# A change to a kernel

A Trainium2 kernel in Tile. Each change is traced through the code before it is run; then its result is given, and at the end why.

## The inputs

From the reference program:

~~~python
D_MODEL = 1024
BATCH = 1
SEQ = 256
DEPTH = 2
HEAD_DIM = 64
N_MIXERS = 4
GROUP_WIDTH = D_MODEL // N_MIXERS
N_HEADS = GROUP_WIDTH // HEAD_DIM
ROPE_THETA = 10000.0
EPS = 1e-6
Q_BLOCK = 128
NEG_INF = -1e30
NSA_CMP_LEN = 32
NSA_CMP_STRIDE = 16
NSA_SLC_LEN = 64
NSA_TOP_N = 16
NSA_WINDOW = 512
NSA_FORCED_LOCAL = 2
DIFF_HALF = HEAD_DIM // 2
MLSTM_CHUNK = 64
MLSTM_CONV = 4
DILATED_PATTERNS = ((128, 1), (512, 4), (2048, 16))
DILATED_PAD = 2048
D_FF = ((8 * D_MODEL + 3 * 256 - 1) // (3 * 256)) * 256
IN_SPLITS = (
    GROUP_WIDTH,
    HEAD_DIM, HEAD_DIM,
    HEAD_DIM, HEAD_DIM,
    HEAD_DIM, HEAD_DIM,
    3 * N_HEADS,
    GROUP_WIDTH, GROUP_WIDTH, GROUP_WIDTH,
    GROUP_WIDTH, GROUP_WIDTH,
    N_HEADS, N_HEADS, GROUP_WIDTH,
    GROUP_WIDTH, GROUP_WIDTH, GROUP_WIDTH,
)
D_IN = sum(IN_SPLITS)
kernel_name = 'hybrid_nsa_diff_mlstm_dilated_trunk'
_drawn_inputs = setup_inputs
def setup_inputs(seed: int = 0) -> dict:
    key = jax.random.key(seed)
    k = jax.random.split(key, 20)
    f32 = jnp.float32
    def normal(kk, shape, scale):
        return jax.random.normal(kk, shape, f32) * scale
    def gain(kk, shape):
        return 1.0 + 0.02 * jax.random.normal(kk, shape, f32)
    forget_bias = jnp.linspace(3.0, 6.0, N_HEADS, dtype=f32)
    mlstm_gate_b = jnp.stack([normal(k[10], (DEPTH, N_HEADS), 0.1),
                              forget_bias + normal(k[11], (DEPTH, N_HEADS), 0.1)], axis=1)
    return {
        'x': normal(k[0], (BATCH, SEQ, D_MODEL), 1.0),
        'norm_mix': gain(k[1], (DEPTH, D_MODEL)),
        'w_in': normal(k[2], (DEPTH, D_MODEL, D_IN), D_MODEL ** -0.5),
        'nsa_cmp_pos': normal(k[3], (DEPTH, 2, NSA_CMP_LEN, HEAD_DIM), 0.1),
        'nsa_cmp_w': normal(k[4], (DEPTH, 2, NSA_CMP_LEN * HEAD_DIM, HEAD_DIM), (NSA_CMP_LEN * HEAD_DIM) ** -0.5),
        'diff_lambda': normal(k[5], (DEPTH, 4, DIFF_HALF), 0.1),
        'diff_norm': gain(k[6], (DEPTH, HEAD_DIM)),
        'mlstm_conv_w': normal(k[7], (DEPTH, MLSTM_CONV, GROUP_WIDTH), MLSTM_CONV ** -0.5),
        'mlstm_conv_b': normal(k[8], (DEPTH, GROUP_WIDTH), 0.02),
        'mlstm_wq': normal(k[9], (DEPTH, N_HEADS, HEAD_DIM, HEAD_DIM), HEAD_DIM ** -0.5),
        'mlstm_wk': normal(k[12], (DEPTH, N_HEADS, HEAD_DIM, HEAD_DIM), HEAD_DIM ** -0.5),
        'mlstm_gate_b': mlstm_gate_b,
        'mlstm_norm': gain(k[13], (DEPTH, GROUP_WIDTH)),
        'w_out': normal(k[14], (DEPTH, D_MODEL, D_MODEL), D_MODEL ** -0.5),
        'norm_ffn': gain(k[15], (DEPTH, D_MODEL)),
        'w_gate': normal(k[16], (DEPTH, D_MODEL, D_FF), D_MODEL ** -0.5),
        'w_up': normal(k[17], (DEPTH, D_MODEL, D_FF), D_MODEL ** -0.5),
        'w_down': normal(k[18], (DEPTH, D_FF, D_MODEL), D_FF ** -0.5),
        'norm_final': gain(k[19], (D_MODEL,)),
    }
def setup_inputs(seed=0):
    import zlib
    import numpy as np
    out = dict(_drawn_inputs(seed))
    spreads = {}
    factors = {'diff_norm': 4.89,
     'mlstm_conv_b': 4.437,
     'mlstm_norm': 7.387,
     'norm_ffn': 2.781,
     'norm_final': 7.98,
     'nsa_cmp_pos': 3.115}
    for name, (base, spread) in spreads.items():
        noise = np.random.default_rng([zlib.crc32(name.encode()), seed]).standard_normal(out[name].shape)
        drawn = base * np.exp(spread * noise) if base else spread * noise
        out[name] = jnp.asarray(drawn.astype(out[name].dtype))
    for name, factor in factors.items():
        out[name] = (out[name] * factor).astype(out[name].dtype)
    return out
~~~

## The kernel

This version passes the check below. Parts that the changes do not touch are left out, as marked.

~~~python
import math
from contextlib import ExitStack
import numpy as np
import concourse.bass as bass
import concourse.tile as tile
from concourse import mybir
from concourse._compat import with_exitstack
F32 = mybir.dt.float32
F32R = mybir.dt.float32r
BF = mybir.dt.bfloat16
AF = mybir.ActivationFunctionType
OP = mybir.AluOpType
AX = mybir.AxisListType
PSUM = bass.MemoryType.PSUM
P = 128
SEQ = 256
D = 1024
NH = 4
HD = 64
KB = D // P
D_IN = 2964
D_FF = 2816
# ... lines 23 to 28 stand in the diff
            ag=(640, 12), bq=(652, 256), bk=(908, 256), bv=(1164, 256), cu=(1420, 256), cv=(1676, 256),
            ci=(1932, 4), cf=(1936, 4), co=(1940, 256), dq=(2196, 256), dk=(2452, 256), dv=(2708, 256))
_ORDER = ['aq', 'ks', 'kw', 'kc', 'vc', 'vs', 'vw', 'ag', 'ci', 'cf', 'cu', 'cv', 'co',
          'bq', 'bk', 'dq', 'dk', 'bv', 'dv']
COL = {}
_c = 0
for _n in _ORDER:
    COL[_n] = _c
    _c += _SRC[_n][1]
CHUNKS = [(c, min(512, D_IN - c)) for c in range(0, D_IN, 512)]
FSEG = [(0, 256)] + [(256 + 512 * i, 512) for i in range(5)]
GORD = [0, 2, 1, 3]
_KC = dict(cos64=128, sin64=128, cos32=64, sin32=64, mdiag=128, moff=128, cadd=30, c01=30, bdk=2, bd60=4, sel=64)
KOFF = {}
_c = 0
for _n, _w in _KC.items():
    KOFF[_n] = _c
    _c += _w
KCOLS = _c
_KB = dict(ident=128, causal=256, mdil=256, causalT=128)
BOFF = {}
_c = 0
for _n, _w in _KB.items():
    BOFF[_n] = _c
# ... lines 53 to 60 stand in the diff
    par = ctx.enter_context(tc.tile_pool(name="par", bufs=2))
    wp = ctx.enter_context(tc.tile_pool(name="wp", bufs=2))
    work = ctx.enter_context(tc.tile_pool(name="work", bufs=1))
    sm = ctx.enter_context(tc.tile_pool(name="sm", bufs=2))
    ps = ctx.enter_context(tc.tile_pool(name="ps", bufs=1, space=PSUM))
    def mmbank(name):
        return ps.tile([P, 512], F32, name=name, tag="mm", bufs=4)
    def aux(name):
        return ps.tile([P, 512], F32, name=name, tag="aux", bufs=3)
    def pvbank(name):
        return ps.tile([P, 512], F32, name=name, tag="pv", bufs=1)
    xs = const.tile([P, 2, D], F32, name="xs")
# ... lines 73 to 81 stand in the diff
        return kbt[:, BOFF[n]:BOFF[n] + _KB[n]]
    bigp = ctx.enter_context(tc.tile_pool(name="bigp", bufs=1))
    cur = {}
    slot = [0]
    def t4():
# ... lines 87 to 94 stand in the diff
        return work.tile([P, NH, HD], F32, name=name, tag="w256", bufs=4)
    def halves(name):
        return [work.tile([P, 2, SEQ], F32R, name=name + str(i), tag="aT", bufs=12) for i in range(2)]
    nhalf = const.tile([P, 8], F32, name="nhalf")
    V.memset(nhalf, -0.5)
    uT = const.tile([P, 2, 260], F32, name="uT")
    G.memset(uT[:, :, 0:3], 0.0)
    v1c = const.tile([P, 2, NH, HD + 1], F32, name="v1c")
    v1d = const.tile([P, 2, NH, HD + 1], F32, name="v1d")
    for v in (v1c, v1d):
        G.memset(v[:, :, :, HD:HD + 1], 1.0)
# ... lines 106 to 132 stand in the diff
        V.tensor_tensor(out=lp, in0=d['lamv'][:, 0:4:2, :], in1=d['lamv'][:, 1:4:2, :], op=OP.mult)
        V.tensor_reduce(out=ls, in_=lp, op=OP.add, axis=AX.X)
        le = par.tile([P, 2], F32, name="le")
        S.activation(le, ls, AF.Exp)
        d['nlam'] = par.tile([P, 1], F32, name="nlam")
        V.scalar_tensor_tensor(out=d['nlam'], in0=le[:, 1:2], scalar=-lam_init, in1=le[:, 0:1],
                               op0=OP.add, op1=OP.subtract)
        d['subg'] = par.tile([P, HD], F32, name="subg")
        V.tensor_scalar(d['subg'], d['dnorm'], 1.0 - lam_init, None, op0=OP.mult)
        d['hgh'] = par.tile([P, 256], F32, name="hgh")
        V.tensor_scalar(d['hgh'], d['mnorm'], 0.5, None, op0=OP.mult)
        return d
    def weight_unit(src):
        n = src.shape[-1]
# ... lines 147 to 155 stand in the diff
        T.matmul(acc, xh, wl, start=False, stop=False)
        T.matmul(acc, xl, wh, start=False, stop=last)
    def rstd_of(ms, shape, name):
        e = sm.tile([P] + shape, F32, name=name + "e")
        r = sm.tile([P] + shape, F32, name=name)
        n = 1
        for s in shape:
            n *= s
        G.tensor_scalar(e, ms, EPS, None, op0=OP.add)
        nh = nhalf[:, :n]
        if len(shape) == 2:
# ... lines 167 to 194 stand in the diff
        t2 = w512("rope2")[:, :n * w].rearrange("p (n w) -> p n w", n=n)
        eng.tensor_tensor(out=dst, in0=zsrc, in1=c[:, None, :].to_broadcast([P, n, w]), op=OP.mult)
        eng.tensor_tensor(out=t2[:, :, 0:hd], in0=zsrc[:, :, hd:w],
# ... lines 198 to 204 stand in the diff
        def zc(n, t, w):
            return z[:, t, COL[n]:COL[n] + w]
# ... lines 207 to 215 stand in the diff
        pv5 = pc.rearrange("p (m a q r) -> p m q a r", m=2, a=16, q=8, r=2)
        for half in range(2):
            q = slice(64 * half, 64 * half + 64)
            S.activation(ext[q, :, :, 0:16], pv5[q, :, :, :, half], AF.Copy)
        py = aux("yT")
        yv = py[:, 0:36].rearrange("p (m n) -> p m n", m=2)
        for m in range(2):
            cw = t4().rearrange("p (q n) -> p q n", q=8)
            G.dma_start(cw, cmpw[l, :, m])
            for p in range(8):
                T.matmul(yv[:, m, :], cw[:, p, :], ext[:, m, p, :], start=(p == 0), stop=(p == 7))
        ys = work.tile([P, 2, 18], F32, name="ys")
        S.activation(ys, yv, AF.Copy)
        rk = work.tile([P, NCMP], F32, name="rk")
        rv = work.tile([P, NH, NCMP], F32, name="rv")
        for half in range(2):
            q = slice(64 * half, 64 * half + 64)
            V.tensor_tensor(out=rk[q], in0=ys[q, 0, half:half + 15],
                            in1=ys[q, 0, 16 + half:17 + half].to_broadcast([64, NCMP]), op=OP.add)
# ... lines 235 to 240 left out
        V.tensor_tensor(out=kcb, in0=pk[:, None, 0:NCMP].to_broadcast([P, 2, NCMP]), in1=kc('bdk')[:, :, None].to_broadcast([P, 2, NCMP]), op=OP.mult)
        vcb = work.tile([60, NH, HD], F32, name="vcb")
        V.tensor_tensor(out=vcb, in0=heads(pk[0:60, 256:512], 4), in1=kc('bd60', 60)[:, :, None].to_broadcast([60, NH, HD]),
                        op=OP.mult)
# ... lines 245 to 249 left out
        S.activation(q0, heads(pq, 2), AF.Copy, scale=0.125)
# ... lines 251 to 257 left out
        V.tensor_scalar(gs, gs, 0.5, 0.5, op0=OP.mult, op1=OP.add)
        def m4(n):
            return kc(n).rearrange("p (t n) -> p t n", t=2)
        cs = work.tile([P, 2, NH, NCMP], F32, name="cs")
        nm = sm.tile([P, 2, NH], F32, name="cnm")
        pcv = pcs[:, 0:120].rearrange("p (t h n) -> p t h n", t=2, h=4)
        for t in range(2):
            V.tensor_tensor(out=cs[:, t], in0=pcv[:, t], in1=m4('cadd')[:, t, None, :].to_broadcast([P, NH, NCMP]),
                            op=OP.add)
        V.tensor_reduce(out=nm, in_=cs, op=OP.max, axis=AX.X)
        V.tensor_tensor(out=cs, in0=cs, in1=nm[:, :, :, None].to_broadcast([P, 2, NH, NCMP]), op=OP.subtract)
        S.activation(cs, cs, AF.Exp)
        for t in range(2):
            V.tensor_tensor(out=cs[:, t], in0=cs[:, t], in1=m4('c01')[:, t, None, :].to_broadcast([P, NH, NCMP]),
                            op=OP.mult)
        zz = sm.tile([P, 2, NH], F32, name="czz")
        V.tensor_reduce(out=zz, in_=cs, op=OP.add, axis=AX.X)
        V.tensor_scalar(zz, zz, 1e-30, None, op0=OP.max)
        V.reciprocal(out=zz, in_=zz)
        V.tensor_tensor(out=zz, in0=zz, in1=gs[:, :, 0:4], op=OP.mult)
        V.tensor_tensor(out=cs, in0=cs, in1=zz[:, :, :, None].to_broadcast([P, 2, NH, NCMP]), op=OP.mult)
        pct = aux("csT")
        for t in range(2):
            T.transpose(pct[0:60, t * P:(t + 1) * P], cs[:, t].rearrange("p h n -> p (h n)"), ident)
        cT = work.tile([60, SEQ], F32, name="cT")
        S.activation(cT, pct[0:60, 0:SEQ], AF.Copy)
        pco = aux("ocmp")
# ... lines 285 to 311 stand in the diff
                    if t == 1 or b == 0:
# ... lines 313 to 320 stand in the diff
                    for m in range(2):
                        S.activation(pm[:, b, m, 0:ns * P].rearrange("p (s k) -> p s k", s=ns), s4[:, m], AF.Exp,
                                     bias=nma[:, h, m:m + 1], accum_out=zs[:, h, m:m + 1])
                pT = t4().rearrange("p (b m s k) -> p b m s k", b=2, m=2, s=2)
                for s in range(ns):
                    pt = aux("pTa")
                    for b in range(2):
                        for m in range(2):
                            i = 2 * b + m
                            T.transpose(pt[:, i * P:(i + 1) * P], pm[:, b, m, s * P:(s + 1) * P], ident)
                    p5 = pt.rearrange("p (b m k) -> p b m k", b=2, m=2)
                    if s == 0:
                        S.activation(pT[:, :, :, s, :], p5, AF.Copy)
                    else:
                        V.tensor_copy(pT[:, :, :, s, :], p5)
                for b in range(2):
                    h = 2 * b + r
                    for m, vn in enumerate(('vs', 'vw')):
                        for s in range(ns):
# ... lines 340 to 349 left out
    def mixer_c(l, z, d, o):
        ci = COL['ci']
        gt = sm.tile([P, 2, 8], F32, name="gt")
        V.tensor_tensor(out=gt, in0=z[:, :, ci:ci + 8], in1=d['gateb'][:, None, :].to_broadcast([P, 2, 8]), op=OP.add)
        fa = sm.tile([P, 2, NH], F32, name="fa")
        S.activation(fa, gt[:, :, 4:8], AF.Abs)
        S.activation(fa, fa, AF.Exp, scale=-1.0)
        w = sm.tile([P, 2, NH], F32, name="lw")
        V.tensor_scalar(w, fa, 2.0, None, op0=OP.add)
        V.reciprocal(out=w, in_=w)
        V.tensor_tensor(out=w, in0=w, in1=fa, op=OP.mult)
        w2 = sm.tile([P, 2, NH], F32, name="lw2")
        V.tensor_tensor(out=w2, in0=w, in1=w, op=OP.mult)
        pl = sm.tile([P, 2, NH], F32, name="lpl")
        V.tensor_scalar(pl, w2, 1.0 / 15.0, None, op0=OP.mult)
        for c in (13.0, 11.0, 9.0, 7.0, 5.0, 3.0):
            V.scalar_tensor_tensor(out=pl, in0=pl, scalar=1.0 / c, in1=w2, op0=OP.add, op1=OP.mult)
        V.scalar_tensor_tensor(out=pl, in0=pl, scalar=1.0, in1=w, op0=OP.add, op1=OP.mult)
        lf = sm.tile([P, 2, NH], F32, name="lf")
        V.tensor_scalar(lf, gt[:, :, 4:8], 0.0, None, op0=OP.min)
        V.scalar_tensor_tensor(out=lf, in0=pl, scalar=-2.0, in1=lf, op0=OP.mult, op1=OP.add)
        pg = aux("gT")
        for t in range(2):
            T.transpose(pg[0:4, t * P:(t + 1) * P], lf[:, t, :], ident)
            T.transpose(pg[0:4, 256 + t * P:256 + (t + 1) * P], gt[:, t, 0:4], ident)
        rF, rG, rM = (w256("rows").rearrange("p a b -> p (a b)")[0:4] for _ in range(3))
        V.tensor_tensor_scan(out=rF, data0=ones4, data1=pg[0:4, 0:256], initial=0.0, op0=OP.mult, op1=OP.add)
# ... lines 377 to 383 stand in the diff
        for a in (nmh, nml):
            V.tensor_copy(a[:, 256:384], a[:, 128:256].bitcast(F32))
        pb = aux("gB")
        for t in range(2):
            T.transpose(pb[:, t * 8:t * 8 + 4], rG[:, t * P:(t + 1) * P], ident[0:4, 0:4])
            T.transpose(pb[:, t * 8 + 4:t * 8 + 8], rF[:, t * P:(t + 1) * P], ident[0:4, 0:4])
        gm = sm.tile([P, 2, 8], F32, name="gm")
        V.tensor_copy(gm, pb[:, 0:16].rearrange("p (t n) -> p t n", t=2))
        emt = sm.tile([P, 2, NH], F32, name="emt")
        S.activation(emt, gm[:, :, 4:8], AF.Exp, scale=-1.0)
        cu = COL['cu']
        pu = aux("uTp")
        for t in range(2):
            for b in range(2):
                T.transpose(pu[:, b * SEQ + t * P:b * SEQ + (t + 1) * P], z[:, t, cu + b * P:cu + (b + 1) * P], ident)
        S.activation(uT[:, :, 3:259], heads(pu, 2), AF.Copy)
        uc = q512("uc")
        cw = d['conv']
        for b in range(2):
            V.tensor_scalar(uc[:, b], uT[:, b, 3:259], cw[:, b, 3:4], cw[:, b, 4:5], op0=OP.mult, op1=OP.add)
            for j in (2, 1, 0):
                V.scalar_tensor_tensor(out=uc[:, b], in0=uT[:, b, j:j + 256], scalar=cw[:, b, j:j + 1], in1=uc[:, b],
                                       op0=OP.mult, op1=OP.add)
        th = q512("th")
        S.activation(th, uc, AF.Tanh, scale=0.5)
        V.scalar_tensor_tensor(out=uc, in0=th, scalar=1.0, in1=uc, op0=OP.add, op1=OP.mult)
        qk = []
        for i, sc in enumerate((1.0, 0.25 * 0.125)):
            pq = aux("qkc")
            for b in range(2):
                T.matmul(pq[:, b * SEQ:(b + 1) * SEQ], d['wqk'][:, i, b, :], uc[:, b], start=True, stop=True)
            a = q512("qkc")
            S.activation(a, heads(pq, 2), AF.Copy, scale=sc)
            qk.append(a)
        qT, kT = qk
        em = []
        for r in range(2):
            q = slice(64 * r, 64 * r + 64)
            er = heads(t4()[:, 0:768], 2)
            em.append(er)
# ... lines 424 to 431 stand in the diff
                S.activation(er[:, b, 256:384], pe[:, 256:384], AF.Exp, bias=gm[:, 1, h:h + 1])
            for st in range(2):
                n = 256 if st == 0 else 128
                pS = aux("sC")
                for b in range(2):
                    T.matmul(pS[:, b * n:(b + 1) * n], kT[q, b, st * P:(st + 1) * P], qT[q, b, 256 - n:256],
                             start=True, stop=True)
                e = er[:, :, (0 if st == 0 else 256):(256 if st == 0 else 384)]
                V.tensor_tensor(out=e, in0=heads(pS[:, 0:2 * n], 2), in1=e, op=OP.mult)
        cv = COL['cv']
        for t in range(2):
            G.tensor_copy(v1c[:, t, :, 0:HD], heads(z[:, t, cv:cv + 256], 4))
        og = q512("og")
        S.activation(og, z[:, :, COL['co']:COL['co'] + 256], AF.Tanh, scale=0.5)
        V.scalar_tensor_tensor(out=og, in0=og, scalar=1.0, in1=d['hgh'][:, None, :].to_broadcast([P, 2, 256]),
                               op0=OP.add, op1=OP.mult)
        for t in range(2):
            po = pvbank("oc")
            for h in range(NH):
                dst = po[:, h * 65:(h + 1) * 65]
# ... lines 452 to 457 left out
            p4 = heads(po[:, 0:260], 4)
# ... lines 459 to 464 left out
            sq = w256("hsq")
            S.activation(sq, hh, AF.Square, scale=0.125)
            ms = sm.tile([P, NH], F32, name="hms")
# ... lines 468 to 472 left out
    def qk_T(z, col, n, hd, scale, tag, eng):
# ... lines 474 to 481 left out
        qT = q512("qT" + tag)
        kT = q512("kT" + tag)
        S.activation(qT, heads(pq, 2), AF.Copy, scale=scale)
        V.tensor_copy(kT.rearrange("p b t -> p (b t)"), pk)
        return qT, kT
    def mixer_b(l, z, d, o):
        qT, kT = qk_T(z, COL['bq'], 16, 16, 32.0 ** -0.5, "b", G)
        for t in range(2):
            n = P * (t + 1)
            am = heads(t4(), 4)
            for i in range(2):
# ... lines 493 to 495 left out
                for c in range(2):
# ... lines 497 to 499 left out
                    sc = heads(bank[:, 0:2 * n], 2)
# ... lines 501 to 504 left out
                    for b in range(2):
                        S.activation(pmb[:, c, b, 0:n], sc[:, b], AF.Exp, bias=nmb[:, c, b:b + 1],
                                     accum_out=zb[:, c, b:b + 1])
# ... lines 508 to 514 left out
            for s in range(t + 1):
                pt = aux("aT")
# ... lines 517 to 524 left out
            p4 = heads(po[:, 0:256], 4)
            sq = w256("bsq")
# ... lines 527 to 529 left out
            ms = sm.tile([P, NH], F32, name="bms")
# ... lines 531 to 534 left out
    def mixer_d(l, z, d, o):
        qT, kT = qk_T(z, COL['dq'], 8, 32, 0.125, "d", G)
        for t in range(2):
            G.tensor_copy(v1d[:, t, :, 0:HD], heads(z[:, t, COL['dv']:COL['dv'] + 256], 4))
        for t in range(2):
# ... lines 540 to 542 left out
            for r in range(2):
                q = slice(64 * r, 64 * r + 64)
                bank = aux("sd")
                sc = heads(bank[:, 0:2 * n], 2)
                for b in range(2):
                    T.matmul(sc[:, b], qT[q, b, t * P:(t + 1) * P], kT[q, b, 0:n], start=True, stop=False)
                    T.matmul(sc[:, b], kbc('ident'), kbc('causal')[:, 0:P] if t == 0 else kbc('mdil'), start=False,
                             stop=True)
                V.tensor_reduce(out=nmd[:, r], in_=sc, op=OP.max, axis=AX.X, negate=True)
                for b in range(2):
                    S.activation(pm[:, 2 * b + r, 0:n], sc[:, b], AF.Exp, bias=nmd[:, r, b:b + 1])
            dT = t4().rearrange("p (s h k) -> p s h k", s=2, h=NH)
            for s in range(t + 1):
                pt = aux("dT")
                for h in range(NH):
                    T.transpose(pt[:, h * P:(h + 1) * P], pm[:, h, s * P:(s + 1) * P], ident)
                mul = kc('mdiag' if s == t else 'moff')
                V.tensor_tensor(out=dT[:, s], in0=heads(pt, 4), in1=mul[:, None, :].to_broadcast([P, NH, P]), op=OP.mult)
            po = pvbank("od")
            for h in range(NH):
                for s in range(t + 1):
                    T.matmul(po[:, h * 65:(h + 1) * 65], dT[:, s, h, :], v1d[:, s, h, :], start=(s == 0), stop=(s == t))
            p4 = heads(po[:, 0:260], 4)
            rz = sm.tile([P, NH], F32, name="rzd")
# ... lines 567 to 584 stand in the diff
        def finish(i, o):
            pt = aux("oT")
            for t in range(2):
                for b in range(2):
                    T.transpose(pt[:, b * SEQ + t * P:b * SEQ + (t + 1) * P], o[:, t, b * P:(b + 1) * P], ident)
            hi, lo = oT[i] = halves("oT")
            S.activation(hi, heads(pt, 2), AF.Copy)
            V.tensor_tensor(out=lo, in0=heads(pt, 2), in1=hi.bitcast(F32), op=OP.subtract)
        def group(i, f):
# ... lines 594 to 610 stand in the diff
                group(1, mixer_c)
        group(2, mixer_b)
# ... lines 613 to 635 stand in the diff
            G.tensor_scalar(rh[t], rs[t], 0.5, None, op0=OP.mult)
            G.tensor_tensor(out=r2[t], in0=rh[t], in1=rs[t], op=OP.mult)
        gT = bigp.tile([P, NFB * 2 * SEQ], F32R, name="gT", tag="big").rearrange("p (k a t) -> p k a t", a=2, k=NFB)
        off = 0
        blk = 0
        for si, (f0, fw) in enumerate(FSEG):
# ... lines 642 to 655 stand in the diff
                ua = acc[1][t] if nb == 2 else acc[0][t][:, 256:512]
                th = w512("fth")[:, 0:fw]
                S.activation(th, ga, AF.Tanh, scale=rh[t])
                V.scalar_tensor_tensor(out=th, in0=th, scalar=1.0, in1=ga, op0=OP.add, op1=OP.mult)
                V.scalar_tensor_tensor(out=th, in0=th, scalar=r2[t], in1=ua, op0=OP.mult, op1=OP.mult)
                pt = aux("gTp")
                for j in range(nk):
                    T.transpose(pt[:, j * P:(j + 1) * P], th[:, j * P:(j + 1) * P], ident)
                pv = pt[:, 0:fw].rearrange("p (j t) -> p j t", j=nk)
                hi, lo = (gT[:, blk:blk + nk, i, t * P:(t + 1) * P] for i in range(2))
# ... lines 666 to 681 stand in the diff
    def put(n, a):
        a = np.asarray(a, np.float32)
        kf[:a.shape[0], KOFF[n]:KOFF[n] + _KC[n]] = a.reshape(a.shape[0], -1)
    for dim, tag in ((64, '64'), (32, '32')):
        inv = (np.float32(1.0) / (np.float32(10000.0) ** (np.arange(0, dim, 2, dtype=np.float32) / np.float32(dim)))).astype(np.float32)
        ang = (np.arange(SEQ, dtype=np.float32)[:, None] * inv[None, :]).astype(np.float32)
        c, s = np.cos(ang), np.sin(ang)
        put('cos' + tag, np.concatenate([c, c], 1).reshape(2, P, dim).transpose(1, 0, 2))
        put('sin' + tag, np.concatenate([-s, s], 1).reshape(2, P, dim).transpose(1, 0, 2))
    i = np.arange(P)
# ... lines 692 to 696 left out
    t = np.arange(SEQ)
    ok = (np.arange(NCMP)[None, :] * 16 + 31 <= t[:, None])
    put('c01', ok.reshape(2, P, NCMP).transpose(1, 0, 2))
    put('cadd', np.where(ok, 0.0, NEG).reshape(2, P, NCMP).transpose(1, 0, 2))
# ... lines 701 to 705 left out
    put('sel', np.tile(np.eye(64), (2, 1)))
    kb = np.zeros((P, BCOLS), np.float32)
    kb[:, BOFF['ident']:BOFF['ident'] + P] = np.eye(P)
    tm = np.where(df.T >= 0, 0.0, NEG)
    kb[:, BOFF['causal']:BOFF['causal'] + 256] = np.tile(tm, (1, 2))
    kb[:, BOFF['causalT']:BOFF['causalT'] + P] = tm.T
    off = np.where(mult(df.T + P) > 0, 0.0, NEG)
    kb[:, BOFF['mdil']:BOFF['mdil'] + 256] = np.concatenate([off, tm], 1)
    return np.eye(P, dtype=np.float32), kf, kb.astype(ml_dtypes.bfloat16)
def _layout(inp):
    c = np.ascontiguousarray
    f = {k: np.asarray(v) for k, v in inp.items()}
    a = {}
    a['x'] = c(f['x'].reshape(SEQ, D))
    def blocks(w, segs):
        L, r, _ = w.shape
        w4 = w.reshape(L, r // P, P, -1).transpose(0, 2, 1, 3)
        return c(np.concatenate([w4[..., s].reshape(L, P, -1) for s in segs], axis=-1))
    order = np.concatenate([np.arange(_SRC[n][0], _SRC[n][0] + _SRC[n][1]) for n in _ORDER])
    a['w_in'] = blocks(f['w_in'][:, :, order], [slice(c0, c0 + w) for c0, w in CHUNKS])
    wo = f['w_out'].reshape(DEPTH, 4, 256, D)[:, GORD].reshape(DEPTH, D, D)
    a['w_out'] = blocks(wo, [slice(None)])
    gu = np.concatenate([f['w_gate'], f['w_up']], axis=-1)
    segs = []
    for f0, fw in FSEG:
        gi, ui = np.arange(f0, f0 + fw), np.arange(D_FF + f0, D_FF + f0 + fw)
# ... lines 732 to 759 stand in the diff
    nc = bacc.Bacc("TRN2", target_bir_lowering=False, num_devices=1)
    a = _layout(inputs)
    arrays, args = {}, []
    for n in _ARGS:
        arrays[f"in_{n}_dram"] = a[n]
        args.append(nc.dram_tensor(f"in_{n}_dram", a[n].shape, mybir.dt.from_np(a[n].dtype), kind="ExternalInput").ap())
    args.append(nc.dram_tensor("out_0_dram", (SEQ, D), F32, kind="ExternalOutput").ap())
    with tile.TileContext(nc) as tc:
        trunk(tc, *args)
    r = run_bass_kernel_spmd(nc, [arrays], core_ids=[0])
    return r.results[0]["out_0_dram"].reshape(1, SEQ, D)
~~~

## The check

Each version is built for the chip and then run in the instruction-level simulator with its race detector on. The run must end, and the outputs must be finite and agree with the reference within bounds. A version can fail by a data race, a semaphore race, a deadlock, NaN or inf, wrong values, a read of memory that it has not written, or a refusal by the build. The simulator fills memory that was never written with NaN and refuses most reads of bytes that still belong to an earlier tile. Tile gives a tile its slot at its first write; tiles of one tag take their slots in the order in which the code first writes them, while other ready work may be reordered; a deadlock over slots is found when the kernel is built.

## Change 1, to the kernel above

~~~diff
--- before.py
+++ after.py
@@ -23,6 +23,7 @@
 NFB = D_FF // P
 DEPTH = 2
 EPS = 1e-6
+SPLIT_PRIO = 400
 NCMP = 15
 NEG = -1e30
 _SRC = dict(aq=(0, 256), kc=(256, 64), vc=(320, 64), ks=(384, 64), vs=(448, 64), kw=(512, 64), vw=(576, 64),
@@ -53,8 +54,7 @@
     _c += _w
 BCOLS = _c
 @with_exitstack
-def trunk(ctx, tc, x, w_in, w_out, w_gu, w_dn, gains, gfin, cmpw, cmppos, lamv, dnorm, convp, wqk, gateb, mnorm,
-          ident_d, kf, kb, out):
+def trunk(ctx, tc, x, w_in, w_out, w_gu, w_dn, gains, gfin, cmpw, chan, rowp, ident_d, kf, kb, out):
     nc = tc.nc
     V, S, G, T = nc.vector, nc.scalar, nc.gpsimd, nc.tensor
     const = ctx.enter_context(tc.tile_pool(name="const", bufs=1))
@@ -73,9 +73,11 @@
     ident = const.tile([P, P], F32, name="ident")
     kft = const.tile([P, KCOLS], F32, name="kft")
     kbt = const.tile([P, BCOLS], BF, name="kbt")
-    S.dma_start(ident, ident_d)
-    for t in range(2):
-        S.dma_start(xs[:, t, :], x[t * P:(t + 1) * P, :])
+    gain = const.tile([P, DEPTH, 2, KB], F32, name="gain")
+    nc.sync.dma_start(ident, ident_d)
+    for h in range(2):
+        nc.sync.dma_start(xs[:, 0, h * 512:(h + 1) * 512], x[0:P, h * 512:(h + 1) * 512])
+    S.dma_start(gain, gains)
     def kc(n, rows=P):
         return kft[0:rows, KOFF[n]:KOFF[n] + _KC[n]]
     def kbc(n):
@@ -87,8 +89,8 @@
         i = 2 * D_IN + slot[0] % 6 * 1024
         slot[0] += 1
         return cur['big'][:, i:i + 1024]
-    def q512(name):
-        return work.tile([P, 2, SEQ], F32, name=name, tag="q512", bufs=6)
+    def q512(name, dt=F32):
+        return work.tile([P, 2, SEQ], dt, name=name, tag="q512", bufs=6)
     def w512(name):
         return work.tile([P, 512], F32, name=name, tag="w512", bufs=4)
     def w256(name):
@@ -106,27 +108,19 @@
     def bcast(ap):
         return ap.partition_broadcast(P)
     pars = []
-    def gain_tile(src):
-        g = par.tile([P, D], F32, name="gain", bufs=1)
-        G.dma_start(g, bcast(src))
-        return g
     def load_params(l):
         d = {}
-        d['gmix'] = gain_tile(gains[l, 0])
-        d['posr'] = par.tile([P, 2, 8, 2], F32, name="posr")
-        G.dma_start(d['posr'], cmppos[l])
-        d['gateb'] = par.tile([P, 8], F32, name="gateb")
-        G.dma_start(d['gateb'], bcast(gateb[l]))
-        d['conv'] = par.tile([P, 2, 5], F32, name="conv")
-        G.dma_start(d['conv'], convp[l])
-        d['wqk'] = par.tile([P, 2, 2, P], F32, name="wqk", bufs=1)
-        G.dma_start(d['wqk'], wqk[l])
-        d['mnorm'] = par.tile([P, 256], F32, name="mnorm")
-        G.dma_start(d['mnorm'], bcast(mnorm[l]))
-        d['lamv'] = par.tile([P, 4, 32], F32, name="lamv")
-        G.dma_start(d['lamv'], bcast(lamv[l]))
-        d['dnorm'] = par.tile([P, HD], F32, name="dnorm")
-        G.dma_start(d['dnorm'], bcast(dnorm[l]))
+        ch = par.tile([P, 554], F32, name="chan")
+        nc.sync.dma_start(ch, chan[l])
+        d['posr'] = ch[:, 0:32].rearrange("p (m q c) -> p m q c", m=2, q=8)
+        d['conv'] = ch[:, 32:42].rearrange("p (b j) -> p b j", b=2)
+        d['wqk'] = ch[:, 42:554].rearrange("p (i b n) -> p i b n", i=2, b=2)
+        rw = par.tile([P, 456], F32, name="rowp")
+        nc.sync.dma_start(rw, bcast(rowp[l]))
+        d['gateb'] = rw[:, 0:8]
+        d['mnorm'] = rw[:, 8:264]
+        d['lamv'] = rw[:, 264:392].rearrange("p (a b) -> p a b", a=4)
+        d['dnorm'] = rw[:, 392:456]
         lam_init = 0.8 - 0.6 * math.exp(-0.3 * l)
         lp = par.tile([P, 2, 32], F32, name="lp")
         ls = par.tile([P, 2], F32, name="ls")
@@ -147,9 +141,10 @@
         raw = wp.tile([P, 1024], F32, name="wraw", bufs=4)
         hi = wp.tile([P, 1024], F32R, name="whi", bufs=4)
         lo = wp.tile([P, 1024], F32R, name="wlo", bufs=4)
-        nc.sync.dma_start(raw[:, :n], src)
-        S.activation(hi[:, :n], raw[:, :n], AF.Copy)
-        V.tensor_tensor(out=lo[:, :n], in0=raw[:, :n], in1=hi[:, :n].bitcast(F32), op=OP.subtract)
+        with tc.high_priority(offset=SPLIT_PRIO):
+            nc.sync.dma_start(raw[:, :n], src)
+            S.activation(hi[:, :n], raw[:, :n], AF.Copy)
+            V.tensor_tensor(out=lo[:, :n], in0=raw[:, :n], in1=hi[:, :n].bitcast(F32), op=OP.subtract)
         return hi, lo
     def product(acc, xh, xl, wh, wl, first, last):
         T.matmul(acc, xh, wh, start=first, stop=False)
@@ -167,28 +162,26 @@
             nh = nh.rearrange("p (a b) -> p a b", a=shape[0])
         G.tensor_tensor(out=r, in0=e, in1=nh, op=OP.pow)
         return r
-    def norm_in(gain, tag):
+    def norm_in(gn, tag):
         pairs = [halves("hT") for _ in range(4)]
         rs = []
         for t in range(2):
             for h in range(2):
-                xg = w512("xg")
-                V.tensor_tensor(out=xg, in0=xs[:, t, h * 512:(h + 1) * 512], in1=gain[:, h * 512:(h + 1) * 512],
-                                op=OP.mult)
                 pt = aux("xT")
                 for j in range(4):
-                    T.transpose(pt[:, j * P:(j + 1) * P], xg[:, j * P:(j + 1) * P], ident)
-                p4 = pt.rearrange("p (j t) -> p j t", j=4)
-                for i in range(2):
-                    hi, lo = (a[:, :, t * P:(t + 1) * P] for a in pairs[2 * h + i])
-                    S.activation(hi, p4[:, 2 * i:2 * i + 2], AF.Copy)
-                    V.tensor_tensor(out=lo, in0=p4[:, 2 * i:2 * i + 2], in1=hi.bitcast(F32), op=OP.subtract)
+                    k = 4 * h + j
+                    pj = pt[:, j * P:(j + 1) * P]
+                    T.transpose(pj, xs[:, t, k * P:(k + 1) * P], ident)
+                    hi, lo = (a[:, k % 2, t * P:(t + 1) * P] for a in pairs[k // 2])
+                    S.activation(hi, pj, AF.Copy, scale=gn[:, k:k + 1])
+                    V.scalar_tensor_tensor(out=lo, in0=pj, scalar=gn[:, k:k + 1], in1=hi.bitcast(F32), op0=OP.mult,
+                                           op1=OP.subtract)
             sq = work.tile([P, D], BF, name="sq", bufs=1)
             ms = sm.tile([P, 1], F32, name="ms" + tag)
             S.activation(sq, xs[:, t, :], AF.Square, scale=1.0 / 32.0, accum_out=ms)
             rs.append(rstd_of(ms, [1], f"rstd{tag}{t}"))
         return pairs, rs
-    def rope(eng, zsrc, n, hd, t, dst):
+    def rope(eng, zsrc, n, hd, t, dst, twice=()):
         c = kc('cos64' if hd == 32 else 'cos32').rearrange("p (t d) -> p t d", t=2)[:, t, :]
         s = kc('sin64' if hd == 32 else 'sin32').rearrange("p (t d) -> p t d", t=2)[:, t, :]
         w = 2 * hd
@@ -198,7 +191,13 @@
                           in1=s[:, None, 0:hd].to_broadcast([P, n, hd]), op=OP.mult)
         eng.tensor_tensor(out=t2[:, :, hd:w], in0=zsrc[:, :, 0:hd],
                           in1=s[:, None, hd:w].to_broadcast([P, n, hd]), op=OP.mult)
-        eng.tensor_tensor(out=dst, in0=dst, in1=t2, op=OP.add)
+        if not twice:
+            eng.tensor_tensor(out=dst, in0=dst, in1=t2, op=OP.add)
+        for a, b, out in twice:
+            bc = [P, b - a, 2, w]
+            eng.tensor_tensor(out=out.rearrange("p (n c w) -> p n c w", c=2, w=w),
+                              in0=dst[:, a:b, None, :].to_broadcast(bc), in1=t2[:, a:b, None, :].to_broadcast(bc),
+                              op=OP.add)
     def heads(ap, n):
         return ap.rearrange("p (n w) -> p n w", n=n)
     def mixer_a(l, z, d, o):
@@ -207,9 +206,8 @@
         pc = aux("cT")
         for m, n in enumerate(('kc', 'vc')):
             for t in range(2):
-                src = zc(n, t, 64)[:, None, :].to_broadcast([P, 2, 64])
                 dup = w256("dup").rearrange("p a b -> p (a b)")[:, 0:P]
-                G.tensor_copy(heads(dup, 2), src)
+                G.tensor_copy(heads(dup, 2), zc(n, t, 64)[:, None, :].to_broadcast([P, 2, 64]))
                 T.transpose(pc[:, m * 256 + t * P:m * 256 + (t + 1) * P], dup, ident)
         ext = work.tile([P, 2, 8, 18], F32, name="ext")
         G.tensor_copy(ext[:, :, :, 16:18], d['posr'])
@@ -285,27 +283,35 @@
         for t in range(2):
             T.matmul(pco[:, t * 256:(t + 1) * 256], cT[:, t * P:(t + 1) * P], vcb.rearrange("p h d -> p (h d)"), start=True, stop=True)
         S.activation(o, heads(pco, 2), AF.Copy)
-        pr = aux("qTr")
+        pr = [aux("qTr") for _ in range(2)]
         pkk = aux("kTr")
         for t in range(2):
             ra = w512("ra")[:, 0:384]
-            rope(G, heads(z[:, t, COL['aq']:COL['aq'] + 384], 6), 6, 32, t, heads(ra, 6))
-            rd = w256("rd").rearrange("p (a b) d -> p a b d", a=2)
-            G.tensor_copy(rd, heads(ra[:, 256:384], 2)[:, :, None, :].to_broadcast([P, 2, 2, 64]))
-            for b in range(2):
-                T.transpose(pr[:, b * SEQ + t * P:b * SEQ + (t + 1) * P], ra[:, b * P:(b + 1) * P], ident)
-                T.transpose(pkk[:, (2 * t + b) * P:(2 * t + b + 1) * P], rd[:, b].rearrange("p a b -> p (a b)"), ident)
-        qT = q512("qTa")
-        kT = q512("kTa").rearrange("p s (m k) -> p s m k", m=2)
-        S.activation(qT, heads(pr, 2), AF.Copy, scale=0.125)
-        V.tensor_copy(kT.rearrange("p s m k -> p (s m k)"), pkk)
+            qd = w512("qd")
+            kd = w256("kd").rearrange("p a b -> p (a b)")
+            rope(G, heads(z[:, t, COL['aq']:COL['aq'] + 384], 6), 6, 32, t, heads(ra, 6), ((0, 4, qd), (4, 6, kd)))
+            for h in range(NH):
+                T.transpose(pr[h // 2][:, (h % 2) * SEQ + t * P:(h % 2) * SEQ + (t + 1) * P], qd[:, h * P:(h + 1) * P],
+                            ident)
+            for m in range(2):
+                T.transpose(pkk[:, (2 * t + m) * P:(2 * t + m + 1) * P], kd[:, m * P:(m + 1) * P], ident)
+        qs = [q512("qTa", F32R) for _ in range(2)]
+        kh = q512("kTa", F32R).rearrange("p s (m k) -> p s m k", m=2)
+        kl = q512("kTa", F32R)[0:64].rearrange("p s (m k) -> p s m k", m=2)
+        for i in range(2):
+            p3 = heads(pr[i], 2)
+            S.activation(qs[i], p3, AF.Copy, scale=0.125)
+            V.scalar_tensor_tensor(out=qs[i][64:P], in0=p3[64:P], scalar=0.125, in1=qs[i][64:P].bitcast(F32),
+                                   op0=OP.mult, op1=OP.subtract)
+        k4 = pkk.rearrange("p (s m k) -> p s m k", s=2, m=2)
+        S.activation(kh, k4, AF.Copy)
+        V.tensor_tensor(out=kl, in0=k4[0:64], in1=kh[0:64].bitcast(F32), op=OP.subtract)
         for t in range(2):
             ns = t + 1
             zs = sm.tile([P, NH, 2], F32, name="zsa")
             nma = sm.tile([P, NH, 2], F32, name="nma")
             po = pvbank("oa")
             for r in range(2):
-                q = slice(64 * r, 64 * r + 64)
                 pm = t4().rearrange("p (b m k) -> p b m k", b=2, m=2)
                 for b in range(2):
                     h = 2 * b + r
@@ -313,8 +319,9 @@
                         bank = aux("sa")
                     off = 0 if t else b * 256
                     sc = bank[:, off:off + 256 * ns]
-                    T.matmul(sc, qT[q, b, t * P:(t + 1) * P], kT[q, 0:ns].rearrange("p s m k -> p (s m k)"),
-                             start=True, stop=False)
+                    qh = qs[h // 2][:, h % 2, t * P:(t + 1) * P]
+                    T.matmul(sc, qh, kh[:, 0:ns].rearrange("p s m k -> p (s m k)"), start=True, stop=False)
+                    T.matmul(sc, qh[0:64], kl[:, 0:ns].rearrange("p s m k -> p (s m k)"), start=False, stop=False)
                     T.matmul(sc[:, 256 * t:], kbc('ident'), kbc('causal'), start=False, stop=True)
                     s4 = sc.rearrange("p (s m k) -> p m s k", s=ns, m=2)
                     V.tensor_reduce(out=nma[:, h], in_=s4, op=OP.max, axis=AX.XY, negate=True)
@@ -377,7 +384,7 @@
         V.tensor_tensor(out=rG, in0=pg[0:4, 256:512], in1=rF, op=OP.subtract)
         V.tensor_tensor_scan(out=rM, data0=ones4, data1=rG, initial=0.0, op0=OP.mult, op1=OP.max)
         V.tensor_tensor(out=rF, in0=rF, in1=rM, op=OP.add)
-        nmh, nml = (work.tile([4, 384], F32R, name="nm", bufs=2) for _ in range(2))
+        nmh, nml = negm[0:4], negm[32:36]
         V.tensor_scalar(nmh[:, 0:256], rM, -1.0, None, op0=OP.mult)
         V.scalar_tensor_tensor(out=nml[:, 0:256], in0=rM, scalar=-1.0, in1=nmh[:, 0:256].bitcast(F32),
                                op0=OP.mult, op1=OP.subtract)
@@ -424,8 +431,7 @@
             for b in range(2):
                 h = 2 * b + r
                 pe = aux("eC")
-                T.matmul(pe[:, 0:384], selrow[:, h], nmh, start=True, stop=False)
-                T.matmul(pe[:, 0:384], selrow[:, h], nml, start=False, stop=False)
+                T.matmul(pe[:, 0:384], selrow[:, h], negm, start=True, stop=False)
                 for off in (0, 256):
                     T.matmul(pe[:, off:off + P], kbc('ident'), kbc('causalT'), start=False, stop=off > 0)
                 S.activation(er[:, b, 0:256], pe[:, 0:256], AF.Exp, bias=gm[:, 0, h:h + 1])
@@ -567,18 +573,21 @@
             V.reciprocal(out=rz, in_=p4[:, :, HD])
             V.tensor_tensor(out=heads(o[:, t], 4), in0=p4[:, :, 0:HD],
                             in1=rz[:, :, None].to_broadcast([P, NH, HD]), op=OP.mult)
-    S.dma_start(kft, kf)
-    S.dma_start(kbt, kb)
-    selrow = const.tile([4, NH, P], F32R, name="selrow")
-    V.tensor_copy(selrow, ident[0:4, 0:4, None].to_broadcast([4, NH, P]))
+    selrow = const.tile([36, NH, P], F32R, name="selrow")
+    negm = const.tile([36, 384], F32R, name="negm")
     ones4 = const.tile([4, SEQ], F32, name="ones4")
-    V.memset(ones4, 1.0)
     sel = const.tile([P, 256], F32, name="sel")
-    V.tensor_copy(heads(sel, 4), kc('sel')[:, None, :].to_broadcast([P, NH, HD]))
-    d = load_params(0)
+    def load_consts():
+        nc.sync.dma_start(kft, kf)
+        nc.sync.dma_start(kbt, kb)
+        for a in (selrow.rearrange("p h n -> p (h n)"), negm):
+            V.tensor_scalar(a, ident[0:36, 0:1].to_broadcast([36, a.shape[1]]), 0.0, None, op0=OP.mult)
+        for r in (0, 32):
+            V.tensor_copy(selrow[r:r + 4], ident[r:r + 4, r:r + 4, None].to_broadcast([4, NH, P]))
+        V.memset(ones4, 1.0)
+        V.tensor_copy(heads(sel, 4), kc('sel')[:, None, :].to_broadcast([P, NH, HD]))
     for l in range(DEPTH):
-        hT, rs = norm_in(d['gmix'], "m")
-        gffn = gain_tile(gains[l, 1])
+        hT, rs = norm_in(gain[:, l, 0], "m")
         cur['big'] = bigp.tile([P, 2 * D_IN + 6 * 1024], F32, name="zbig", tag="big")
         z = cur['big'][:, 0:2 * D_IN].rearrange("p (t c) -> p t c", t=2)
         oT = [None] * 4
@@ -594,17 +603,30 @@
             o = work.tile([P, 2, 256], F32, name="o", bufs=2)
             f(l, z, d, o)
             finish(i, o)
+        def columns(src, nu, w, accs, pairs, first):
+            units = []
+            for u in range(nu):
+                units.append(weight_unit(src[:, u * 2 * w:(u + 1) * 2 * w]))
+                if l == 0 and first and u == 0 and pairs is hT0:
+                    nc.sync.dma_start(xs[:, 1], x[P:2 * P])
+            steps = [(u, t) for u in range(nu) for t in range(2)]
+            if first:
+                steps.sort(key=lambda v: v[1])
+            for u, t in steps:
+                wh, wl = units[u]
+                for k in range(2):
+                    xh, xl = (a[:, k, t * P:(t + 1) * P] for a in pairs[u])
+                    cs = slice(k * w, (k + 1) * w)
+                    product(accs[t], xh, xl, wh[:, cs], wl[:, cs], u == 0 and k == 0, u == nu - 1 and k == 1)
+        hT0 = hT
         for c, (c0, w) in enumerate(CHUNKS):
-            acc = [mmbank(f"zp{t}") for t in range(2)]
-            for u in range(4):
-                wh, wl = weight_unit(w_in[l, :, 8 * c0 + u * 2 * w:8 * c0 + (u + 1) * 2 * w])
-                for t in range(2):
-                    for k in range(2):
-                        xh, xl = (a[:, k, t * P:(t + 1) * P] for a in hT[u])
-                        cs = slice(k * w, (k + 1) * w)
-                        product(acc[t][:, 0:w], xh, xl, wh[:, cs], wl[:, cs], u == 0 and k == 0, u == 3 and k == 1)
+            acc = [mmbank(f"zp{t}")[:, 0:w] for t in range(2)]
+            columns(w_in[l, :, 8 * c0:8 * (c0 + w)], 4, w, acc, hT, c == 0)
+            if l == 0 and c == 0:
+                load_consts()
+                d = load_params(0)
             for t in range(2):
-                S.activation(z[:, t, c0:c0 + w], acc[t][:, 0:w], AF.Copy, scale=rs[t])
+                S.activation(z[:, t, c0:c0 + w], acc[t], AF.Copy, scale=rs[t])
             if c == 1:
                 group(0, mixer_a)
             if c == 2:
@@ -613,23 +635,27 @@
         group(3, mixer_d)
         def wide(src, opair, nblk, name):
             acc = [[mmbank(f"{name}{t}{h}") for h in range(2)] for t in range(2)]
-            for kk in range(nblk):
-                wh, wl = weight_unit(src[:, kk * D:(kk + 1) * D])
+            def step(kk, t, h, w):
+                xh, xl = (a[:, t * P:(t + 1) * P] for a in opair(kk))
+                cs = slice(h * 512, (h + 1) * 512)
+                product(acc[t][h], xh, xl, w[0][:, cs], w[1][:, cs], kk == 0, kk == nblk - 1)
+            tail = nblk - 4
+            for kk in range(tail):
+                w = weight_unit(src[:, kk * D:(kk + 1) * D])
                 for t in range(2):
-                    xh, xl = (a[:, t * P:(t + 1) * P] for a in opair(kk))
                     for h in range(2):
-                        cs = slice(h * 512, (h + 1) * 512)
-                        product(acc[t][h], xh, xl, wh[:, cs], wl[:, cs], kk == 0, kk == nblk - 1)
+                        step(kk, t, h, w)
+            ws = [weight_unit(src[:, kk * D:(kk + 1) * D]) for kk in range(tail, nblk)]
             for t in range(2):
                 for h in range(2):
+                    for kk in range(tail, nblk):
+                        step(kk, t, h, ws[kk - tail])
                     xx = xs[:, t, h * 512:(h + 1) * 512]
                     V.tensor_tensor(out=xx, in0=acc[t][h], in1=xx, op=OP.add)
         wide(w_out[l], lambda kk: [a[:, kk % 2] for a in oT[kk // 2]], KB, "op")
-        hT, rs = norm_in(gffn, "f")
+        hT, rs = norm_in(gain[:, l, 1], "f")
         if l + 1 < DEPTH:
             d = load_params(l + 1)
-        else:
-            gf = gain_tile(gfin[0])
         rh = [sm.tile([P, 1], F32, name=f"rh{t}") for t in range(2)]
         r2 = [sm.tile([P, 1], F32, name=f"r2{t}") for t in range(2)]
         for t in range(2):
@@ -642,14 +668,8 @@
             nb = 2 if fw == 512 else 1
             acc = [[mmbank(f"f{i}{t}") for t in range(2)] for i in range(nb)]
             for i in range(nb):
-                for u in range(4):
-                    wh, wl = weight_unit(w_gu[l, :, off:off + 1024])
-                    off += 1024
-                    for t in range(2):
-                        for k in range(2):
-                            xh, xl = (a[:, k, t * P:(t + 1) * P] for a in hT[u])
-                            cs = slice(k * 512, (k + 1) * 512)
-                            product(acc[i][t], xh, xl, wh[:, cs], wl[:, cs], u == 0 and k == 0, u == 3 and k == 1)
+                columns(w_gu[l, :, off:off + 4096], 4, 512, acc[i], hT, si == 0)
+                off += 4096
             nk = fw // P
             for t in range(2):
                 ga = acc[0][t][:, 0:fw]
@@ -666,16 +686,26 @@
                 S.activation(hi, pv, AF.Copy)
                 V.tensor_tensor(out=lo, in0=pv, in1=hi.bitcast(F32), op=OP.subtract)
             blk += nk
+        if l + 1 == DEPTH:
+            gf = par.tile([P, D], F32, name="gfin", bufs=1)
+            nc.sync.dma_start(gf, bcast(gfin[0]))
         wide(w_dn[l], lambda kk: [gT[:, kk, i] for i in range(2)], NFB, "dn")
     yy = bigp.tile([P, 2, D], F32, name="yy", tag="big")
     for t in range(2):
-        sq = work.tile([P, D], BF, name="sq", bufs=1)
-        ms = sm.tile([P, 1], F32, name="msfin")
-        S.activation(sq, xs[:, t, :], AF.Square, scale=1.0 / 32.0, accum_out=ms)
-        r = rstd_of(ms, [1], f"rfin{t}")
-        y = yy[:, t]
-        V.scalar_tensor_tensor(out=y, in0=xs[:, t, :], scalar=r, in1=gf, op0=OP.mult, op1=OP.mult)
-        nc.sync.dma_start(out[t * P:(t + 1) * P, :], y)
+        ms = sm.tile([P, 2], F32, name="msfin")
+        for h in range(2):
+            hs = slice(h * 512, (h + 1) * 512)
+            sq = work.tile([P, D], BF, name="sq", bufs=1)[:, hs]
+            S.activation(sq, xs[:, t, hs], AF.Square, scale=1.0 / 32.0, accum_out=ms[:, h:h + 1])
+            (G if h == 0 else V).tensor_tensor(out=yy[:, t, hs], in0=xs[:, t, hs], in1=gf[:, hs], op=OP.mult)
+        e = sm.tile([P, 1], F32, name="efin")
+        V.scalar_tensor_tensor(out=e, in0=ms[:, 0:1], scalar=EPS, in1=ms[:, 1:2], op0=OP.add, op1=OP.add)
+        r = sm.tile([P, 1], F32, name="rfin")
+        G.tensor_tensor(out=r, in0=e, in1=nhalf[:, 0:1], op=OP.pow)
+        S.activation(yy[:, t, 0:512], yy[:, t, 0:512], AF.Copy, scale=r)
+        V.tensor_scalar(yy[:, t, 512:D], yy[:, t, 512:D], r, None, op0=OP.mult)
+        for h, q in ((0, S), (1, nc.sync)):
+            q.dma_start(out[t * P:(t + 1) * P, h * 512:(h + 1) * 512], yy[:, t, h * 512:(h + 1) * 512])
 def _consts():
     import ml_dtypes
     kf = np.zeros((P, KCOLS), np.float32)
@@ -732,28 +762,26 @@
         segs += [np.concatenate([gi, ui])] if fw == 256 else [gi, ui]
     a['w_gu'] = blocks(gu, segs)
     a['w_dn'] = blocks(f['w_down'], [slice(None)])
-    a['gains'] = c(np.stack([f['norm_mix'], f['norm_ffn']], axis=1))
+    g = np.stack([f['norm_mix'], f['norm_ffn']], axis=1)
+    a['gains'] = c(g.reshape(DEPTH, 2, KB, P).transpose(3, 0, 1, 2))
     a['gfin'] = c(f['norm_final'].reshape(1, D))
     w = f['nsa_cmp_w'].reshape(DEPTH, 2, 2, 8, 2, HD, HD)
     a['cmpw'] = c(w.transpose(0, 4, 5, 1, 3, 2, 6).reshape(DEPTH, P, 2, 8, P))
     w = f['nsa_cmp_pos'].reshape(DEPTH, 2, 2, 8, 2, HD)
-    a['cmppos'] = c(w.transpose(0, 4, 5, 1, 3, 2).reshape(DEPTH, P, 2, 8, 2))
-    a['lamv'] = c(f['diff_lambda'])
-    a['dnorm'] = c(f['diff_norm'])
+    pos = w.transpose(0, 4, 5, 1, 3, 2).reshape(DEPTH, P, 32)
     cw = np.concatenate([f['mlstm_conv_w'], f['mlstm_conv_b'][:, None]], axis=1)
-    a['convp'] = c(cw.reshape(DEPTH, 5, 2, P).transpose(0, 3, 2, 1))
+    conv = cw.reshape(DEPTH, 5, 2, P).transpose(0, 3, 2, 1).reshape(DEPTH, P, 10)
     wqk = np.zeros((DEPTH, P, 2, 2, P), f['mlstm_wq'].dtype)
     for i, n in enumerate(('mlstm_wq', 'mlstm_wk')):
         for h in range(NH):
             r = 64 * (h % 2)
             wqk[:, r:r + 64, i, h // 2, r:r + 64] = f[n][:, h]
-    a['wqk'] = wqk
-    a['gateb'] = c(f['mlstm_gate_b'].reshape(DEPTH, 8))
-    a['mnorm'] = c(f['mlstm_norm'])
+    a['chan'] = c(np.concatenate([pos, conv, wqk.reshape(DEPTH, P, 512)], axis=-1))
+    a['rowp'] = c(np.concatenate([f['mlstm_gate_b'].reshape(DEPTH, 8), f['mlstm_norm'],
+                                  f['diff_lambda'].reshape(DEPTH, 128), f['diff_norm']], axis=-1))
     a['ident'], a['kf'], a['kb'] = _consts()
     return a
-_ARGS = ['x', 'w_in', 'w_out', 'w_gu', 'w_dn', 'gains', 'gfin', 'cmpw', 'cmppos', 'lamv', 'dnorm', 'convp', 'wqk',
-         'gateb', 'mnorm', 'ident', 'kf', 'kb']
+_ARGS = ['x', 'w_in', 'w_out', 'w_gu', 'w_dn', 'gains', 'gfin', 'cmpw', 'chan', 'rowp', 'ident', 'kf', 'kb']
 def kernel(**inputs):
     import concourse.bacc as bacc
     from concourse.bass_utils import run_bass_kernel_spmd
~~~

### Trace

1. Hunks in order:
 - `SPLIT_PRIO = 400` is a Python constant. `trunk` now takes `chan` and `rowp` in place of six parameter tensors.
 - Input loads: `gain` is a new const tile [128, 2, 2, 8]; `ident`, both halves of `xs[:, 0]` and `gains` are loaded. The loop that loaded `xs[:, t, :]` for t = 0, 1 is gone.
 - `q512` gains a dtype argument.
 - `load_params` makes two loads (554 and 456 columns) and slices them.
 - `weight_unit` wraps its DMA and split in `tc.high_priority`.
 - `norm_in` transposes `xs` directly and applies the gain at PSUM evacuation.
 - `rope` gets a duplicating output.
 - `mixer_a` uses split F32R q and k; tags aux, w512, w256, q512.
 - `mixer_c` puts both halves of the negated maximum into one [36, 384] tile, `negm`.
 - Constants move to `load_consts`.
 - `columns` replaces two loops and contains a DMA of `xs[:, 1]`.
 - `wide` has a four-block tail; `gf` is loaded late; the final norm is split by halves; the host layout follows.

2. Duplicated rope.
 `qd` takes heads 0..3, each twice, 64 wide: 4·2·64 = 512 columns. `kd` takes heads 4, 5: 2·2·64 = 256. Both match their tiles. The adds run on GpSimd over `ra`, `rope2` and `qd`/`kd`, all SBUF, so the rule that GpSimd cannot touch PSUM is not met.
 w512 has 4 slots. First writes at t=0 are ra, rope2, qd; at t=1 ra, rope2, qd. The fifth takes the slot of the first `ra`, whose last reader is the second `twice` add of t=0. That add waits on nothing later. No cycle.

3. Aux banks in `mixer_a`.
 Tag aux has 3 slots. `pr[0]`, `pr[1]` and `pkk` are live together, exactly three. First writes at t=0 are h=0 into `pr[0]`, h=2 into `pr[1]`, then `pkk`. The preceding `pco` ends at `S.activation(o, heads(pco, 2), AF.Copy)`, which needs no fourth bank. The next aux tile, "sa", follows the evacuations `qs`, `kh`, `kl`. Does anything take an aux bank while all three are held? No printed line between does.

4. Split scores.
 `S.activation(qs[i], p3, ...)` writes hi on all 128 rows; the Vector line replaces rows 64..127 with 0.125·p3 − hi. `kh` holds k on both halves because `kd` is duplicated. The full-K matmul gives hi·kh + lo·kh; the K=64 matmul with `qh[0:64]` and `kl` adds hi·kl. In the Vector line, one input is PSUM and one is SBUF, so there is at most one PSUM tensor input. The group opens with `start=True` on the first matmul only and closes at the causal one. For t=0 the two b groups share a bank at columns 0 and 256, but each runs to completion before the next starts, and a `first_mm` clears bits, not data. Values hold.

5. `negm`.
 Rows 0..3 and 32..35 are the two halves. `load_consts` zeroes all 36 rows of `negm` and `selrow`, then sets identity at r = 0 and 32, so K=36 reads only written rows and rows 4..31 contribute 0·0. `nml` at partition 32 is written from `rM` and `nmh`, both starting at partition 0, so the two SBUF inputs share a quadrant. `ident` is loaded at the top, and `load_consts` is traced after chunk 0's `columns`, before `mixer_a` at c == 1. `kc`, `kbc`, `sel` and `ones4` all have their writers before their readers.

6. Weights.
 In `columns`, four `weight_unit` calls precede the products; wraw, whi and wlo have bufs=4, so all four fit. The next call's unit 0 waits for this call's products, which need only these four. In `wide`, the last four blocks are likewise four units: for nblk = 8, kk = 0..3 stream and 4..7 are held; for nblk = 22, 0..17 stream and 18..21 are held. Accumulators are 4 mm tiles against bufs=4. `off` advances 4096 per i, matching four 1024 units. Each accumulator sees its `start` at u=0,k=0 first, even after the sort by t. No stall.

7. Parameter slices and final norm.
 `chan`: 32 + 10 + 512 = 554. `rowp`: 8 + 256 + 128 + 64 = 456. Host concatenation is in the same order. `gains` on the host is (P, DEPTH, 2, KB), matching the tile, and gain k·128+p sits at `[p, .., k]`, the channel row after transposition. The final norm sums two halves, each with scale 1/32, plus EPS once, then applies pow −0.5. Arithmetic agrees.

8. `xs[:, 1]`: which line writes it before its first read?
 At the top, `nc.sync.dma_start(xs[:, 0, h * 512:(h + 1) * 512], ...)` for h = 0, 1 covers [0,0:512] and [0,512:1024] only. The only load of the second row block is `nc.sync.dma_start(xs[:, 1], x[P:2 * P])` inside `columns`, under l == 0, first, u == 0.
 At l = 0 the loop opens with `hT, rs = norm_in(gain[:, l, 0], "m")`. It is an ordinary function whose body runs for t in 0, 1 before it returns. At t=0, h=0, j=0 it transposes `xs[:, 0, 0:128]`, written. At t=1, h=0, j=0 it emits `T.transpose(pj, xs[:, 1, 0:128], ident)`; the last is k=7, `xs[:, 1, 896:1024]`. It then emits the Square of `xs[:, 1, :]`.
 `columns` is called afterwards, since it takes `hT` as `pairs`. So all eight transposes and the Square of t=1 are recorded with no earlier write of those bytes.

9. Could scheduling move the DMA ahead of those reads?
 Dependencies follow the order of the code: the reads come first, so the later DMA write is a write-after-read and must wait for them. The DMA also sits outside the `high_priority` block, and a priority only chooses among ready instructions. The DMA therefore follows the reads on every schedule; this is not a race. `xs` is a const tile whose slot is already taken by the `xs[:, 0]` load, so nothing else gives the second half a value. The bytes hold the simulator's NaN fill when TensorE reads them. If only the values were followed, the NaN would travel through hi, lo, `z[:, 1]` and every mixer.

10. Weighing.
 Steps 2 to 7 close. Step 8 is certain at the first layer, within the first norm, before any projection. It is a read of never-written SBUF, with NaN as its consequence; no build rule is shown to refuse it. The forecast is failure by a read of unwritten memory, with NaN as the alternative label for the same event.

Verdict before the run: it reads memory that it has not written, or goes out of bounds (chance of passing: 4 in 100).

### Result

The version produced NaN or inf.

~~~text
NonfiniteError: xT_138 has 16384 nan elements, 100%
~~~

## Trying a fix

Step 8 found it: `xT_138` is an `xT` tile of `norm_in`, and 16384 = 128·128 is one transposed block, all NaN, as a block of the unloaded `xs[:, 1]` would be. The load must precede `norm_in` in the code, so it belongs beside the `xs[:, 0]` loads.

~~~diff
--- before.py
+++ after.py
@@ -79,4 +79,5 @@
         nc.sync.dma_start(xs[:, 0, h * 512:(h + 1) * 512], x[0:P, h * 512:(h + 1) * 512])
     S.dma_start(gain, gains)
+    nc.sync.dma_start(xs[:, 1], x[P:2 * P])
     def kc(n, rows=P):
         return kft[0:rows, KOFF[n]:KOFF[n] + _KC[n]]
@@ -608,6 +609,4 @@
             for u in range(nu):
                 units.append(weight_unit(src[:, u * 2 * w:(u + 1) * 2 * w]))
-                if l == 0 and first and u == 0 and pairs is hT0:
-                    nc.sync.dma_start(xs[:, 1], x[P:2 * P])
             steps = [(u, t) for u in range(nu) for t in range(2)]
             if first:
@@ -619,5 +618,4 @@
                     cs = slice(k * w, (k + 1) * w)
                     product(accs[t], xh, xl, wh[:, cs], wl[:, cs], u == 0 and k == 0, u == nu - 1 and k == 1)
-        hT0 = hT
         for c, (c0, w) in enumerate(CHUNKS):
             acc = [mmbank(f"zp{t}")[:, 0:w] for t in range(2)]
~~~

With the load recorded first, the transposes and the Square of t=1 wait for it, and both row blocks hold data. No tile or slot is added, so the space and slot counts stand. The late load and `hT0` go, and nothing else reads that name. What remains is a fault hidden behind the NaN, such as in the split scores, `negm` or the final norm; steps 4, 5 and 7 make that unlikely. Chance of passing: 88 in 100.

The patched version passed the check.

The pass confirms that placing the load ahead of `norm_in` in the code removes the NaN and that no later fault of this change shows in the check; the patched version was not run on a chip. It cures the fault and adds no order beyond the true dependency. Given up is the place of the second row block's load behind the first weight unit. A load directly before the first `norm_in` would serve too.

## Why change 1 failed

The deciding rule comes from the code and the check's own text: a read takes what earlier code wrote, and memory that nothing wrote holds NaN. Before the change, `for t in range(2):` over `S.dma_start(xs[:, t, :], x[t * P:(t + 1) * P, :])` stood ahead of every `norm_in`. A chip would be harmed too: the first norm would transpose and square leftover SBUF bytes for the second 128 rows (not run).

The trace in hindsight. Step 8 decided it, and step 9 holds; the reported form was not the one put first. False in step 10: "The forecast is failure by a read of unwritten memory, with NaN as the alternative label"; the run reported NaN, with no refusal of the read, and step 9 already had "the simulator's NaN fill". False in step 1: "in place of six parameter tensors"; the signature drops seven: `cmppos`, `lamv`, `dnorm`, `convp`, `wqk`, `gateb` and `mnorm`. Recounted and right: 512 and 256 duplicated columns, 554 and 456 parameter columns, eight t = 1 transposes, tails of four blocks. Step 3's bank count rests partly on left-out lines of `mixer_a`. The patched version keeps the code of steps 2 to 7, which settles those doubts in the simulator only.

To carry over. When a change moves a load later in the code, list every read of those bytes in code order, and check that the load still comes before the first, here in the t = 1 pass of `norm_in`. If the load moves into a helper, its place is that of the helper's call.
